# A change to a kernel

A Trainium2 kernel in Tile for eight cores. Each change is traced through the code before it is run; then its result is given, and at the end why.

## The inputs

From the reference program:

~~~python
D_MODEL = 1024
BATCH = 1
SEQ = 512
DEPTH = 1
CHUNK = 64
D_MIX = D_MODEL
RET_WIDTH = D_MIX // 2
RET_HEADS = 4
RET_HEAD_DIM = RET_WIDTH // RET_HEADS
POOL_WIDTH = D_MIX - RET_WIDTH
POOL_WINDOWS = (2, 4, 8, 16)
POOL_GROUPS = len(POOL_WINDOWS)
POOL_GROUP_WIDTH = POOL_WIDTH // POOL_GROUPS
D_IN = 4 * RET_WIDTH + POOL_WIDTH
ROPE_BASE = 10000.0
N_EXPERTS = 32
TOP_K = 4
D_FF_EXPERT = D_MODEL
SWIGLU_LIMIT = 7.0
SWIGLU_ALPHA = 1.702
MOE_BLOCK = 128
EPS = 1e-6
kernel_name = "hybrid_retention_pool_moe_block"
_drawn_inputs = setup_float32
def setup_float32(seed: int = 0) -> dict:
    key = jax.random.key(0)
    ks = jax.random.split(key, 16)
    f32 = jnp.float32
    L, E, D, F = DEPTH, N_EXPERTS, D_MODEL, D_FF_EXPERT
    return {
        "x": jax.random.normal(ks[0], (BATCH, SEQ, D), f32),
        "norm_mix_w": 1.0 + 0.02 * jax.random.normal(ks[1], (L, D), f32),
        "w_in": jax.random.normal(ks[2], (L, D, D_IN), f32) * D ** -0.5,
        "ret_norm_w": 1.0 + 0.02 * jax.random.normal(ks[3], (L, RET_WIDTH), f32),
        "w_pool": jax.random.normal(ks[4], (L, POOL_GROUPS, POOL_GROUP_WIDTH, POOL_GROUP_WIDTH), f32) * POOL_GROUP_WIDTH ** -0.5,
        "pool_scale": 1.0 + 0.02 * jax.random.normal(ks[5], (L, POOL_WIDTH), f32),
        "w_out": jax.random.normal(ks[6], (L, D_MIX, D), f32) * D_MIX ** -0.5,
        "norm_ffn_w": 1.0 + 0.02 * jax.random.normal(ks[7], (L, D), f32),
        "w_router": jax.random.normal(ks[8], (L, D, E), f32) * D ** -0.5,
        "b_router": 0.01 * jax.random.normal(ks[9], (L, E), f32),
        "w_gu": jax.random.normal(ks[10], (L, E, D, 2 * F), f32) * D ** -0.5,
        "b_gu": 0.02 * jax.random.normal(ks[11], (L, E, 2 * F), f32),
        "w_down": jax.random.normal(ks[12], (L, E, F, D), f32) * F ** -0.5,
        "b_down": 0.02 * jax.random.normal(ks[13], (L, E, D), f32),
        "norm_final_w": 1.0 + 0.02 * jax.random.normal(ks[14], (D,), f32),
    }
def setup_float32(seed=0):
    import zlib
    import numpy as np
    out = dict(_drawn_inputs(seed))
    spreads = {}
    factors = {'ret_norm_w': 3.325, 'b_gu': 6.197, 'b_down': 7.044, 'norm_final_w': 2.87}
    for name, (base, spread) in spreads.items():
        noise = np.random.default_rng([zlib.crc32(name.encode()), seed]).standard_normal(out[name].shape)
        drawn = base * np.exp(spread * noise) if base else spread * noise
        out[name] = __import__('jax').numpy.asarray(drawn.astype(out[name].dtype))
    for name, factor in factors.items():
        out[name] = (out[name] * factor).astype(out[name].dtype)
    return out
def setup_inputs():
    return {k: jnp.asarray(v).astype(jnp.bfloat16) for k, v in setup_float32(0).items()}
~~~

## The kernel

This version passes the check below.

~~~python
import numpy as np
import ml_dtypes
from concourse import bass, mybir
BF = mybir.dt.bfloat16
H16 = mybir.dt.float16
I32 = mybir.dt.int32
F32 = mybir.dt.float32
AF = mybir.ActivationFunctionType
OP = mybir.AluOpType
G8 = [list(range(8))]
EPS = 1e-6
CAP = 104
NWU, NWD, NW2 = 14, 8, 8
DEPTH = 4
def input_shard_spec():
    e8 = ("core_a", "core_b", "hbm")
    return {
        "w_gu": (None, e8, None, None),
        "b_gu": (None, e8, None),
        "w_down": (None, e8, None, None),
    }
def _tables():
    half = 64
    inv = 10000.0 ** (-np.arange(half) / half)
    rope = np.zeros((2, 128, 2, 512), np.float32)
    mask = np.zeros((8, 128, 4, 256), np.float32)
    band = np.zeros((8, 128, 4, 128), np.float32)
    selx = np.zeros((8, 128, 2, 2, 2, 32), np.float32)
    for s in range(2):
        tok = np.concatenate([np.arange(256) + 256 * s, np.arange(256) + 256 * (1 - s)])
        ang = (tok[:, None].astype(np.float32) * inv[None, :].astype(np.float32)).astype(np.float64)
        c, sn = np.cos(ang).T, np.sin(ang).T
        rope[s, :64, 0] = c
        rope[s, 64:, 0] = c
        rope[s, :64, 1] = sn
        rope[s, 64:, 1] = -sn
    for pid in range(8):
        h, s = pid // 2, pid % 2
        gam = 1.0 - 2.0 ** (-5.0 - h)
        tok = np.concatenate([np.arange(256) + 256 * s, np.arange(256) + 256 * (1 - s)])
        m, n = tok[:, None], tok[None, :256]
        d = np.where(m // 64 <= n // 64, gam ** np.abs(n - m), 0.0) * 128 ** -0.5
        mask[pid] = d.reshape(4, 128, 256).transpose(1, 0, 2)
        w = (2, 4, 8, 16)[h]
        src = {0: 0, 1: 3, 2: 1, 3: 0}
        dst = {0: 0, 1: 0, 2: 1, 3: 1}
        for i in range(4):
            m = tok[src[i] * 128:src[i] * 128 + 128][:, None]
            n = tok[dst[i] * 128:dst[i] * 128 + 128][None, :]
            b = np.where((m <= n) & (m > n - w), 1.0 / np.minimum(n + 1, w), 0.0)
            band[pid, :, i] = b - (m == n)
        for sg in range(2):
            lh = 0 if sg == s else 1
            for a in range(2):
                for t in range(16):
                    selx[pid, t * 8 + pid, sg, lh, a, a * 16 + t] = 1.0
    k = np.arange(128)
    con = np.zeros((128, 7, 128), np.float32)
    con[:, 6] = (k[:, None] % 64 == k[None, :] % 64) / 1024.0
    con[:, 0] = np.eye(128)
    con[:, 1] = (k[:, None] <= k[None, :])
    con[:, 2] = np.arange(128)[None, :] + 1
    for r in range(8):
        for t in range(16):
            for a in range(2):
                con[r * 16 + t, 3, ((r % 2) * 2 + a) * 32 + a * 16 + t] = 1.0
            for j in range(4):
                con[r * 16 + t, 4 + j // 2, (j % 2) * 64 + j * 16 + t] = 1.0
    return rope[:, :64], mask, band, selx.reshape(8, 128, 8, 32), con
def kernel(tc, ins, outs):
    nc = tc.nc
    f16 = np.float16
    rope_np, mask_np, band_np, selx_np, con_np = _tables()
    rope_d = nc.inline_tensor(rope_np.astype(f16), "rope_t")
    mask_d = nc.inline_tensor(mask_np.astype(f16), "mask_t")
    band_d = nc.inline_tensor(band_np.astype(f16), "band_t")
    selx_d = nc.inline_tensor(selx_np.astype(f16), "selx_t")
    con_d = nc.inline_tensor(con_np.astype(f16), "con_t")
    pid = nc.partition_id()
    h = pid // 2
    s = pid % 2
    s1 = 1 - s
    x, w_in, w_out = ins["x"], ins["w_in"], ins["w_out"]
    out = outs[0]
    V, S, P_, TE = nc.vector, nc.scalar, nc.gpsimd, nc.tensor
    def after(inst, prev, why):
        tc.add_manual_dep(inst.ins, prev.ins.name, mybir.DependencyInfo(mybir.DependencyClass.Sync, mybir.DependencyReason.DATA), reason=why)
    with tc.sbuf_pool(name="cst", bufs=1) as cp, \
            tc.sbuf_pool(name="wu", bufs=NWU) as wup, \
            tc.sbuf_pool(name="wd", bufs=NWD) as wdp:
        def T(shape, dt, name):
            return cp.tile(shape, dt, name=name)
        pa_cm = tc.sbuf_pool(name="pa", bufs=1)
        ap = pa_cm.__enter__()
        def A(shape, dt, name):
            return ap.tile(shape, dt, name=name)
        xa = A([128, 4, 1024], BF, "xa")
        win = [A([128, 8, 128], BF, f"win{b}") for b in range(5)]
        wn = [w_[:].bitcast(H16) for w_ in win]
        con = T([128, 7, 128], H16, "con")
        ident, tri, iota = con[:, 0], con[:, 1], con[:, 2]
        identb = T([128, 128], BF, "identb")
        ones = T([128, 128], BF, "ones")
        inv128 = A([128, 128], BF, "inv128")
        hsum = T([128, 128], F32, "hsum")
        rope = A([128, 2, 512], H16, "rope")
        mask = A([128, 4, 256], H16, "mask")
        band = A([128, 4, 128], H16, "band")
        selx = A([128, 8, 32], H16, "selx")
        small = A([10, 128], BF, "small")
        bgr = A([64, 128], BF, "bgr")
        wpool = A([128, 128], BF, "wpool")
        wr = A([128, 8, 32], BF, "wr")
        br = A([1, 32], BF, "br")
        nrow = A([1, 2, 1024], BF, "nrow")
        wfn = A([128, 512], BF, "wfn")
        wfl = T([128, 512], BF, "wfl")
        bdn = T([32, 1024], BF, "bdn")
        wo = A([128, 2, 1024], BF, "wo")
        epsc = T([128, 1], F32, "epsc")
        warm = T([128, 512], BF, "warm")
        V.memset(warm[:], 0.0)
        V.memset(epsc[:], EPS)
        one1 = T([128, 1], F32, "one1")
        V.memset(one1[:], 1.0)
        V.memset(ones[:], 1.0)
        V.memset(inv128[:], 1.0 / 128.0)
        S.preload_act_table_set("natural_log_exp_and_others")
        D = nc.sync.dma_start
        D2 = nc.scalar.dma_start
        def load_win(b):
            D(out=win[b][:], in_=w_in[0, :, bass.ds(h * 128 + b * 512, 128)].rearrange("(j p) c -> p j c", p=128))
        def load_x(t):
            st = s if t < 2 else s1
            D(out=xa[:, t], in_=x[0, bass.ds(st * 256 + (t % 2) * 128, 128), :])
        D(out=con[:, 0], in_=con_d[:, 0])
        D2(out=small[0:8, :], in_=ins["norm_mix_w"][0].rearrange("(a p) -> a p", p=128))
        D(out=wr[:].rearrange("p (f c) n -> p f (c n)", f=2), in_=ins["w_router"][0].rearrange("(f p c) n -> p f (c n)", f=2, p=128))
        load_x(0)
        D2(out=small[8:9, :], in_=ins["pool_scale"][0:1, bass.ds(h * 128, 128)])
        D2(out=small[9:10, :], in_=ins["ret_norm_w"][0:1, bass.ds(h * 128, 128)])
        load_x(1)
        load_win(1)
        load_x(2)
        load_x(3)
        load_win(0)
        D(out=rope[0:64], in_=rope_d[bass.ds(s, 1)].rearrange("o p a t -> (o p) a t"))
        load_win(2)
        load_win(4)
        D(out=mask[:], in_=mask_d[bass.ds(pid, 1)].rearrange("o p a t -> (o p) a t"))
        load_win(3)
        D(out=band[:], in_=band_d[bass.ds(pid, 1)].rearrange("o p a t -> (o p) a t"))
        D(out=wpool[:], in_=ins["w_pool"][0, bass.ds(h, 1)].rearrange("o p t -> (o p) t"))
        for kd in range(2):
            D(out=wo[:, kd], in_=w_out[0, bass.ds(h * 128 + kd * 512, 128), :])
        D(out=selx[:], in_=selx_d[bass.ds(pid, 1)].rearrange("o p a t -> (o p) a t"))
        D(out=con[:, 1:7], in_=con_d[:, 1:7])
        D(out=nrow[:, 0], in_=ins["norm_ffn_w"][0:1, :])
        D(out=nrow[:, 1], in_=ins["norm_final_w"][:].rearrange("(o c) -> o c", o=1))
        D(out=br[:], in_=ins["b_router"][0:1, :])
        D(out=bgr[:], in_=ins["b_gu"][0].rearrange("e (b p) -> (e b) p", p=128))
        D(out=bdn[:], in_=ins["b_down"][0])
        wu, wd = {}, {}
        seq = []
        for e in range(4):
            seq += [("u", e, g, gl) for g in range(4) for gl in range(2)]
            seq += [("q" if e == 3 else "d", e, g, 0) for g in range(4)]
        chain = []
        pools = {}
        def ring(kd, e, g, gl):
            i = g * 2 + gl
            return pools["late"] if (kd == "u" and ((e == 1 and i >= 6) or (e == 2 and i < NW2 - 2))) else wup
        def load(n):
            for _ in range(n):
                if not seq:
                    return
                kd, e, g, gl = seq.pop(0)
                if kd == "d":
                    t = wdp.tile([128, 2, 1024], BF, name="wd")
                    src = ins["w_down"][0, e, g * 256:g * 256 + 256, :].rearrange("(j p) c -> p j c", p=128)
                    wd[e, g] = t
                else:
                    t = ring(kd, e, g, gl).tile([128, 8, 256], BF, name="wu")
                    src = ins["w_gu"][0, e] if kd == "u" else ins["w_down"][0, e]
                    c0 = gl * 1024 + g * 256
                    src = src[:, c0:c0 + 256].rearrange("(j p) c -> p j c", p=128)
                    if kd == "u":
                        wu[e, g, gl] = t
                    else:
                        wd[e, g] = t
                nj = src.shape[1] // 2
                for b in range(2):
                    i = D(out=t[:, b * nj:b * nj + nj], in_=src[:, b * nj:b * nj + nj])
                    if len(chain) >= DEPTH:
                        after(i, chain[-DEPTH], "weight pacing")
                    chain.append(i)
        load(8 + 4 + 6)
        mrec = T([128, 2, 1024], BF, "mrec")
        h2all = T([128, 4, 2, 512], H16, "h2all")
        gsel = T([128, 4, 4], H16, "gsel")
        rec = [T([128, 4, 256], BF, f"rec{q}") for q in range(4)]
        fall = [T([128, 8, 256], BF, f"fall{c}") for c in range(2)]
        cm = tc.collective(replica_groups=G8, shared_outs=[t[:] for t in [mrec, h2all, gsel] + rec + fall], sems=9)
        cc = cm.__enter__()
        sems = cc.sems
        def bcast(n, dst, src, **kw):
            return cc.remote_dma_broadcast_einops(dst, src, remote_sem=sems[n], **kw)
        cols = T([128, 10], F32, "cols")
        bgc = T([128, 64], F32, "bgc")
        x1h = T([128, 512], BF, "x1h")
        x1l = T([128, 512], BF, "x1l")
        gT = T([32, 64], BF, "gT")
        rank = T([128, 4, 4], H16, "rank")
        cnt = T([1, 4], I32, "cnt")
        V.tensor_copy(out=identb[:], in_=ident)
        psum_cm = tc.psum_pool(name="psa", bufs=1)
        pp = psum_cm.__enter__()
        pst_cm = tc.psum_pool(name="pst", bufs=2)
        pt = pst_cm.__enter__()
        banks = [pp.tile([128, 512], F32, name=f"bank{i}") for i in range(6)]
        if True:
            turn = [0]
            for t in banks:
                V.memset(t[:], 0.0)
            def ps():
                turn[0] += 1
                return banks[turn[0] % 6]
            def tp(dt):
                return pt.tile([128, 512], F32, name="tp")[:].bitcast(dt)
            def heat(n):
                for i in range(n):
                    TE.matmul(banks[5][:], warm[:, 0:128], warm[:], start=True, stop=True)
            ms_cm = tc.manual_schedule(engines={mybir.EngineType.PE, mybir.EngineType.Activation, mybir.EngineType.DVE, mybir.EngineType.Pool})
            ms_cm.__enter__()
            heat(9)
            pc = tp(BF)
            TE.transpose(pc[:, 0:10], small[:], identb[0:10, 0:10])
            V.tensor_copy(out=cols[:], in_=pc[:, 0:10])
            heat(4)
            xT = A([128, 8, 512], H16, "xT")
            ms = A([128, 4], F32, "ms")
            lnm = A([128, 4], F32, "lnm")
            rstd = A([128, 4], F32, "rstd")
            xn = A([128, 2, 1024], H16, "xn")
            nwb = cols[:, 0:8].unsqueeze(2).broadcast_to([128, 8, 128])
            tps = {}
            def square(t, eng):
                if eng is S:
                    S.activation(out=xn[:, t % 2].bitcast(BF), in_=xa[:, t], func=AF.Square, accum_out=ms[:, t:t + 1])
                else:
                    V.scalar_tensor_tensor(out=xn[:, t % 2].bitcast(BF), in0=xa[:, t], scalar=1.0, in1=xa[:, t], op0=OP.mult, op1=OP.mult, accum_out=ms[:, t:t + 1])
            def lnexp(t):
                S.activation(out=lnm[:, t:t + 1], in_=ms[:, t:t + 1], func=AF.Ln, bias=epsc[:], scale=1.0 / 1024)
                S.activation(out=rstd[:, t:t + 1], in_=lnm[:, t:t + 1], func=AF.Exp, scale=-0.5)
            def scale_x(t):
                V.tensor_scalar(out=xn[:, t % 2], in0=xa[:, t], scalar1=rstd[:, t:t + 1], scalar2=None, op0=OP.mult)
            def turn_x(t):
                tps[t] = tp(H16)
                for j in range(8):
                    TE.transpose(tps[t][:, j * 128:j * 128 + 128], xn[:, t % 2, j * 128:j * 128 + 128], ident)
            def evac_x(t, eng):
                dst, src = xT[:, :, t * 128:t * 128 + 128], tps[t].rearrange("p (j c) -> p j c", j=8)
                (S.copy if eng is S else V.tensor_copy)(out=dst, in_=src)
            def fold(b, eng, j0=0, j1=8):
                eng.tensor_tensor(out=wn[b][:, j0:j1], in0=win[b][:, j0:j1], in1=nwb[:, j0:j1], op=OP.mult)
            def norm_rows():
                for i, dst in enumerate((wfn, wfl)):
                    acc = ps()
                    for hf in range(2):
                        TE.matmul(acc[hf * 64:hf * 64 + 64, :], ones[0:1, 0:64], nrow[:, i, hf * 512:hf * 512 + 512],
                                  start=True, stop=True, tile_position=(0, hf * 64))
                    S.copy(out=dst[:], in_=acc[:])
            qT = A([128, 256], BF, "qT")
            kT = A([128, 512], BF, "kT")
            v = A([128, 4, 128], BF, "v")
            p = A([128, 4, 128], BF, "p")
            def proj_T(acc, b, c0, n):
                for j in range(8):
                    TE.matmul(acc[:, c0:c0 + n], wn[b][:, j, :], xT[:, j, c0:c0 + n], start=j == 0, stop=j == 7)
            def rope_apply(acc, c0, n, dst, nm):
                c = A([128, n], F32, nm + "c")
                r = A([128, n], F32, nm + "s")
                sl = slice(c0, c0 + n)
                V.tensor_tensor(out=c[:], in0=acc[:, sl], in1=rope[:, 0, sl], op=OP.mult)
                V.tensor_tensor(out=r[0:64], in0=acc[64:128, sl], in1=rope[64:128, 1, sl], op=OP.mult)
                V.tensor_tensor(out=r[64:128], in0=acc[0:64, sl], in1=rope[0:64, 1, sl], op=OP.mult)
                V.tensor_tensor(out=dst, in0=c[:], in1=r[:], op=OP.add)
            def natural(acc, b, tiles):
                for t in tiles:
                    for j in range(8):
                        TE.matmul(acc[:, t * 128:t * 128 + 128], xT[:, j, t * 128:t * 128 + 128], wn[b][:, j, :], start=j == 0, stop=j == 7)
            sT = A([128, 4, 256], BF, "sT")
            sg = A([128, 256], F32, "sg")
            gw = A([128, 256], F32, "gw")
            osq = A([128, 256], BF, "osq")
            orr = A([128, 256], F32, "orr")
            mine = A([128, 2, 256], BF, "mine")
            pl = A([128, 256], BF, "pl")
            kacc, lacc, qacc, vacc, gacc, pacc = banks[0], banks[1], banks[2], banks[3], banks[4], banks[5]
            def score(m):
                acc = (banks[0], banks[1])[m % 2]
                TE.matmul(acc[:, 0:256], kT[:, m * 128:m * 128 + 128], qT[:], start=True, stop=True)
                V.tensor_tensor(out=sT[:, m], in0=acc[:, 0:256], in1=mask[:, m], op=OP.mult)
            square(0, S)
            lnexp(0)
            square(1, S)
            lnexp(1)
            scale_x(0)
            turn_x(0)
            heat(2)
            fold(1, P_)
            scale_x(1)
            evac_x(0, V)
            turn_x(1)
            heat(2)
            evac_x(1, V)
            square(2, S)
            square(3, V)
            lnexp(2)
            lnexp(3)
            proj_T(kacc, 1, 0, 256)
            fold(0, P_)
            scale_x(2)
            turn_x(2)
            scale_x(3)
            turn_x(3)
            evac_x(2, V)
            S.copy(out=rope[64:128, 0], in_=rope[0:64, 0])
            S.activation(out=rope[64:128, 1], in_=rope[0:64, 1], func=AF.Copy, scale=-1.0)
            evac_x(3, S)
            rope_apply(kacc, 0, 256, kT[:, 0:256], "k")
            proj_T(qacc, 0, 0, 256)
            fold(2, P_)
            proj_T(lacc, 1, 256, 256)
            rope_apply(qacc, 0, 256, qT[:], "q")
            rope_apply(lacc, 256, 256, kT[:, 256:512], "l")
            natural(vacc, 2, (0, 1, 2, 3))
            S.copy(out=v[:].rearrange("p a b -> p (a b)"), in_=vacc[:])
            fold(4, P_)
            score(0)
            score(1)
            natural(pacc, 4, (0, 1, 3))
            S.copy(out=p[:, 0:2].rearrange("p a b -> p (a b)"), in_=pacc[:, 0:256])
            S.copy(out=p[:, 3], in_=pacc[:, 384:512])
            score(2)
            score(3)
            fold(3, P_, 0, 4)
            fold(3, V, 4, 8)
            proj_T(gacc, 3, 0, 256)
            oT = banks[2]
            for m in range(4):
                TE.matmul(oT[:, 0:256], v[:, m], sT[:, m], start=m == 0, stop=m == 3)
            pq = banks[3]
            TE.matmul(pq[:, 0:128], p[:, 0], band[:, 0], start=True, stop=False)
            TE.matmul(pq[:, 0:128], p[:, 3], band[:, 1], start=False, stop=True)
            TE.matmul(pq[:, 128:256], p[:, 1], band[:, 2], start=True, stop=False)
            TE.matmul(pq[:, 128:256], p[:, 0], band[:, 3], start=False, stop=True)
            S.activation(out=osq[:], in_=oT[:, 0:256], func=AF.Square)
            V.tensor_copy(out=pl[:], in_=pq[:, 0:256])
            S.activation(out=sg[:], in_=gacc[:, 0:256], func=AF.Exp, scale=-1.0)
            V.tensor_scalar(out=gw[:], in0=gacc[:, 0:256], scalar1=cols[:, 9:10], scalar2=None, op0=OP.mult)
            V.tensor_scalar(out=sg[:], in0=sg[:], scalar1=1.0e18, scalar2=None, op0=OP.min)
            oms = banks[0]
            TE.matmul(oms[:, 0:256], inv128[:], osq[:], start=True, stop=True)
            pm = banks[1]
            TE.matmul(pm[:, 0:256], wpool[:], pl[:], start=True, stop=True)
            heat(4)
            S.activation(out=orr[:], in_=oms[:, 0:256], func=AF.Ln, bias=epsc[:])
            S.activation(out=sg[:], in_=sg[:], func=AF.Ln, bias=one1[:])
            V.scalar_tensor_tensor(out=orr[:], in0=orr[:], scalar=0.5, in1=sg[:], op0=OP.mult, op1=OP.add)
            S.activation(out=mine[:, 1], in_=pm[:, 0:256], func=AF.Copy, scale=cols[:, 8:9])
            V.tensor_tensor(out=gw[:], in0=gw[:], in1=oT[:, 0:256], op=OP.mult)
            S.activation(out=orr[:], in_=orr[:], func=AF.Exp, scale=-1.0)
            V.tensor_tensor(out=mine[:, 0], in0=gw[:], in1=orr[:], op=OP.mult)
            par = A([128, 2, 1024], BF, "par")
            for a in range(2):
                for hf in range(2):
                    acc = banks[a * 2 + hf]
                    for kd in (1, 0):
                        TE.matmul(acc[:], mine[:, kd, a * 128:a * 128 + 128], wo[:, kd, hf * 512:hf * 512 + 512], start=kd == 1, stop=kd == 0)
                    if hf == 0:
                        S.copy(out=par[:, a, 0:512], in_=acc[:])
                    else:
                        V.tensor_copy(out=par[:, a, 512:1024], in_=acc[:])
            i = bcast(0, mrec[:], par[:], rearrange="R (t S) a f -> S (R t) a f", sizes={"S": 8})
            cc.wait_inc(sems[0], i, acquire=[mrec[:]])
            turn[0] = 3
            norm_rows()
            V.tensor_copy(out=hsum[:], in_=con[:, 6])
            bt = tp(BF)
            TE.transpose(bt[:, 0:64], bgr[:], identb[0:64, 0:64])
            bv = bgc[:].rearrange("p (e g k f) -> p e k g f", e=4, g=4, k=2)
            bs = bt[:, 0:64].rearrange("p (e k g f) -> p e k g f", e=4, k=2, g=4)
            for e in range(4):
                V.tensor_copy(out=bv[:, e, 0], in_=bs[:, e, 0])
                V.tensor_scalar(out=bv[:, e, 1], in0=bs[:, e, 1], scalar1=1.0, scalar2=None, op0=OP.add)
            x1 = A([128, 512], F32, "x1")
            x1p = ps()
            blocks = [(hf, sg_) for hf in range(2) for sg_ in range(2)]
            for lh in range(2):
                for a in range(2):
                    for b, (hf, sg_) in enumerate(blocks):
                        TE.matmul(x1p[b * 32:b * 32 + 32, :], selx[:, sg_ * 4 + lh * 2 + a, :], xa[:, lh * 2 + a, hf * 512:hf * 512 + 512],
                                  start=lh + a == 0, stop=False, tile_position=(0, b * 32))
            for a in range(2):
                for b, (hf, sg_) in enumerate(blocks):
                    c0 = (sg_ * 2 + a) * 32
                    TE.matmul(x1p[b * 32:b * 32 + 32, :], con[:, 3, c0:c0 + 32], mrec[:, a, hf * 512:hf * 512 + 512],
                              start=False, stop=a == 1, tile_position=(0, b * 32))
            sq = A([128, 512], BF, "sq")
            ssq = A([128, 1], F32, "ssq")
            S.activation(out=sq[:], in_=x1p[:], func=AF.Square, accum_out=ssq[:])
            V.tensor_copy(out=x1[:], in_=x1p[:])
            mp = ps()
            TE.matmul(mp[:, 0:1], hsum[:], ssq[:], start=True, stop=True)
            r1 = A([128, 1], F32, "r1")
            S.activation(out=r1[:], in_=mp[:, 0:1], func=AF.Ln, bias=epsc[:])
            S.activation(out=r1[:], in_=r1[:], func=AF.Exp, scale=-0.5)
            h2 = A([128, 512], H16, "h2")
            V.scalar_tensor_tensor(out=h2[:], in0=x1[:], scalar=r1[:], in1=wfn[:], op0=OP.mult, op1=OP.mult)
            ih = 0
            for hf in range(2):
                ih += bcast(1, h2all[:, :, hf, :], h2[hf * 64:hf * 64 + 64, :], repeat="R (j p) f -> S (R p) j f", sizes={"j": 4, "p": 16})
            ht = tp(H16)
            for c in range(4):
                TE.transpose(ht[:, c * 128:c * 128 + 128], h2[:, c:512:4], ident)
            h2T = A([128, 4, 2, 64], H16, "h2T")
            V.tensor_copy(out=h2T[:].rearrange("p a b c -> p (a b c)"), in_=ht[:, 0:512])
            lg = ps()
            for c in range(4):
                for hf in range(2):
                    TE.matmul(lg[0:64, 0:32], h2T[:, c, hf, :], wr[:, hf * 4 + c, :], start=c + hf == 0, stop=False)
            TE.matmul(lg[0:64, 0:32], ones[0:1, 0:64], br[:], start=False, stop=True)
            top = A([64, 8], F32, "top")
            V.max(out=top[:], in_=lg[0:64, 0:32])
            nmx = A([64, 1], F32, "nmx")
            V.tensor_scalar(out=nmx[:], in0=top[:, 0:1], scalar1=-1.0, scalar2=None, op0=OP.mult)
            ex = A([64, 32], F32, "ex")
            last_exp = S.activation(out=ex[:], in_=lg[0:64, 0:32], func=AF.Exp, bias=nmx[:])
            after(S.preload_act_table_set("sigmoid_and_others"), last_exp, "table order")
            gm = A([64, 32], F32, "gm")
            gs = A([64, 1], F32, "gs")
            V.scalar_tensor_tensor(out=gm[:], in0=lg[0:64, 0:32], scalar=top[:, 3:4], in1=ex[:], op0=OP.is_ge, op1=OP.mult, accum_out=gs[:])
            V.reciprocal(out=gs[:], in_=gs[:])
            gates = A([64, 32], H16, "gates")
            V.tensor_scalar(out=gates[:], in0=gm[:], scalar1=gs[:], scalar2=None, op0=OP.mult)
            ig = bcast(2, gsel[:], gates[:], rearrange="R (j p) (S e) -> S (R p) j e", sizes={"j": 4, "S": 8})
            cc.wait_inc(sems[2], ig, acquire=[gsel[:]])
            cc.wait_inc(sems[1], ih, acquire=[h2all[:]])
            heat(10)
            gt = tp(H16)
            TE.transpose(gt[0:32, 0:64], gates[:], ident[0:64, 0:64])
            V.tensor_copy(out=gT[:], in_=gt[0:32, 0:64])
            bd = ps()
            for hf in range(2):
                TE.matmul(bd[hf * 64:hf * 64 + 64, :], gT[:], bdn[:, hf * 512:hf * 512 + 512], start=True, stop=True, tile_position=(0, hf * 64))
            xb = x1
            V.tensor_tensor(out=xb[:], in0=x1[:], in1=bd[:], op=OP.add)
            S.copy(out=x1h[:], in_=xb[:])
            P_.tensor_tensor(out=x1l[:], in0=xb[:], in1=x1h[:], op=OP.subtract)
            mk = A([128, 4, 4], BF, "mk")
            V.tensor_scalar(out=mk[:], in0=gsel[:], scalar1=0.0, scalar2=None, op0=OP.is_gt)
            rk = ps()
            rk3 = rk[:, 0:16].rearrange("p (j e) -> p j e", j=4)
            TE.matmul(rk3, tri, mk[:], start=True, stop=False)
            for j in range(3):
                TE.matmul(rk3[:, j + 1:4, :], ones[:], mk[:, j:j + 1, :].broadcast_to([128, 3 - j, 4]), start=False, stop=j == 2)
            ct = ps()
            for j in range(4):
                TE.matmul(ct[:, 0:4], ones[:], mk[:, j, :], start=j == 0, stop=j == 3)
            V.tensor_tensor(out=rank[:], in0=rk3, in1=mk[:], op=OP.mult)
            V.tensor_scalar(out=cnt[:], in0=ct[0:1, 0:4], scalar1=1.0, scalar2=float(CAP), op0=OP.max, op1=OP.min)
        ms_cm.__exit__(None, None, None)
        pa_cm.__exit__(None, None, None)
        with tc.sbuf_pool(name="wu2", bufs=NW2) as wup2, tc.sbuf_pool(name="pb", bufs=2) as bp, tc.sbuf_pool(name="pt2", bufs=1) as ap2, \
                tc.manual_schedule(engines={mybir.EngineType.PE, mybir.EngineType.Activation, mybir.EngineType.DVE}):
            pools["late"] = wup2
            load(NW2 + 4)
            selp, upp, dnp = banks[0:2], banks[2:4], banks[4:6]
            GT, Y, regs = {}, {}, {}
            def reg(e):
                n = TE.value_load(cnt[0:1, e:e + 1], min_val=1, max_val=CAP)
                regs[e] = TE.shape_register(e)
                TE.move_shape([regs[e]], [[(1, n)]])
            def dyn(apx, e):
                return apx.shape_from_register(regs[e]) if e in regs else apx
            onehot = {}
            def plan(e):
                Pm = bp.tile([128, 4, CAP], BF, name="P")
                V.tensor_tensor(out=Pm[:], in0=iota[:, 0:CAP].unsqueeze(1).broadcast_to([128, 4, CAP]),
                                in1=rank[:, :, e].unsqueeze(2).broadcast_to([128, 4, CAP]), op=OP.is_equal)
                Pg = bp.tile([128, 4, CAP], H16, name="Pg")
                P_.tensor_tensor(out=Pg[:], in0=Pm[:],
                                 in1=gsel[:, :, e].unsqueeze(2).broadcast_to([128, 4, CAP]), op=OP.mult)
                onehot[e] = (Pm, Pg)
            def select(e):
                Pm = onehot[e][0]
                xg = bp.tile([128, 8, CAP], BF, name="xg")
                for q in range(2):
                    acc = selp[q]
                    for kb in range(4):
                        for j in range(4):
                            TE.matmul(dyn(acc[:, kb * CAP:kb * CAP + CAP], e), h2all[:, j, q, kb * 128:kb * 128 + 128],
                                      dyn(Pm[:, j, :], e), start=j == 0, stop=j == 3)
                    S.copy(out=xg[:, q * 4:q * 4 + 4, :].rearrange("p a b -> p (a b)"), in_=acc[:, 0:4 * CAP])
                return xg
            def up_mm(e, g, xg, fill):
                a3 = upp[g % 2][:, 0:4 * CAP].rearrange("p (a b) -> p a b", a=4)
                for gl in range(2):
                    for f in range(2):
                        for j in range(8):
                            TE.matmul(dyn(a3[:, gl * 2 + f, :], e), wu[e, g, gl][:, j, f * 128:f * 128 + 128], dyn(xg[:, j, :], e),
                                      start=j == 0, stop=j == 7)
                        if fill:
                            fill.pop(0)()
                load(2)
                t4 = bp.tile([128, 4, CAP], BF, name="t4")
                sg_ = bp.tile([128, 2, CAP], BF, name="sig")
                bias = bgc[:, e * 16 + g * 4:e * 16 + g * 4 + 4].unsqueeze(2).broadcast_to([128, 4, CAP])
                V.tensor_tensor(out=t4[:], in0=a3, in1=bias, op=OP.add)
                V.tensor_scalar(out=t4[:, 0:2], in0=t4[:, 0:2], scalar1=7.0, scalar2=None, op0=OP.min)
                sgi = S.activation(out=sg_[:], in_=t4[:, 0:2], func=AF.Sigmoid, scale=1.702)
                return t4, sg_, sgi
            def up_mid(t4):
                V.tensor_scalar(out=t4[:, 2:4], in0=t4[:, 2:4], scalar1=8.0, scalar2=-6.0, op0=OP.min, op1=OP.max)
                V.tensor_tensor(out=t4[:, 2:4], in0=t4[:, 2:4], in1=t4[:, 0:2], op=OP.mult)
            def up(e, xg, fill):
                act = bp.tile([128, 8, CAP], BF, name="act")
                prev = None
                def flush():
                    pt4, psg, pg = prev
                    V.tensor_tensor(out=act[:, pg * 2:pg * 2 + 2, :], in0=pt4[:, 2:4], in1=psg[:], op=OP.mult)
                for g in range(4):
                    t4, sg_, sgi = up_mm(e, g, xg, fill)
                    if prev:
                        flush()
                    up_mid(t4)
                    if g == 1 and e < 3:
                        plan(e + 1)
                    prev = (t4, sg_, g)
                flush()
                return act, sgi
            def gtrans(e):
                Pg = onehot[e][1]
                gt_ = tp(H16)
                for j in range(4):
                    TE.transpose(gt_[0:CAP, j * 128:j * 128 + 128], Pg[:, j, :], ident)
                g_ = T([CAP, 4, 128], H16, f"GT{e}")
                S.copy(out=g_[:].rearrange("p a b -> p (a b)"), in_=gt_[0:CAP, 0:512])
                GT[e] = g_
            def down(e, act):
                yt = bp.tile([128, 8, CAP], BF, name="yt")
                for f0, f1 in ((0, 6), (6, 8)):
                    for b in range(2):
                        for f in range(f0, f1):
                            for d in range(4):
                                db = b * 4 + d
                                TE.matmul(dyn(dnp[b][:, d * CAP:d * CAP + CAP], e), wd[e, f // 2][:, f % 2, db * 128:db * 128 + 128],
                                          dyn(act[:, f, :], e), start=f + d == 0, stop=f == 7, skip_group_check=True)
                for b in range(2):
                    S.copy(out=yt[:, b * 4:b * 4 + 4, :].rearrange("p a b -> p (a b)"), in_=dnp[b][:, 0:4 * CAP])
                load(4)
                return yt
            def ytrans(e, yt):
                yp = tp(BF)
                for db in range(8):
                    TE.transpose(yp[0:CAP, db * 128:db * 128 + 128], yt[:, db, :], identb[:])
                y = T([CAP, 1024], BF, f"y{e}")
                V.tensor_copy(out=y[:], in_=yp[0:CAP, :])
                Y[e] = y
            def scatter(n, es):
                hf, j = n // 4, n % 4
                acc = pt.tile([128, 512], F32, name="tp")
                dst = part0[:, j, hf * 512:hf * 512 + 512]
                ident_add = es == (2,) and j % 2
                if ident_add:
                    TE.matmul(acc[:], identb[:], dst, start=True, stop=False)
                for i, e in enumerate(es):
                    TE.matmul(acc[:], GT[e][:, j, :], Y[e][:, hf * 512:hf * 512 + 512], start=i == 0 and not ident_add, stop=i == len(es) - 1)
                if es == (2,) and not ident_add:
                    V.tensor_tensor(out=dst, in0=acc[:], in1=dst, op=OP.add)
                elif j % 2:
                    S.copy(out=dst, in_=acc[:])
                else:
                    V.tensor_copy(out=dst, in_=acc[:])
            def where(q):
                hf, c = q // 2, q % 2
                return hf, slice(hf * 64, hf * 64 + 64), slice(c * 256, c * 256 + 256), fins[c]
            def pre(q):
                hf, rows, cs, fin = where(q)
                for i, t in enumerate((x1h, x1l)):
                    TE.matmul(fin[rows, 0:256], identb[:, rows], t[:, cs], start=i == 0, stop=False, tile_position=(0, hf * 64))
            fins = selp
            part0 = ap2.tile([128, 4, 1024], BF, name="part0")
            plan(0)
            reg(0)
            xg = select(0)
            yts = {}
            for e in range(4):
                nop = lambda: None
                sc = [lambda n=n: scatter(n, (0, 1) if e == 2 else (2,)) for n in range(8)]
                if e == 0:
                    fill = []
                elif e == 1:
                    fill = [nop] * 3 + [lambda: ytrans(0, yts[0])]
                elif e == 2:
                    fill = [nop] * 3 + [lambda: ytrans(1, yts[1]), nop] + sc
                else:
                    scatter(0, (2,))
                    scatter(1, (2,))
                    fill = []
                    for c in sc[2:]:
                        fill += [nop, c]
                act, sgi = up(e, xg, fill)
                if e < 3:
                    reg(e + 1)
                    xg = select(e + 1)
                    gtrans(e)
                    if e == 2:
                        gtrans(3)
                    yts[e] = down(e, act)
                if e == 2:
                    ytrans(2, yts[2])
            sq2 = ap2.tile([128, 512], BF, name="sq2")
            s2 = ap2.tile([128, 4], F32, name="s2")
            V.memset(s2[:], 0.0)
            scb = [[pt.tile([128, 512], F32, name="tp") for _ in range(2)], upp]
            mp = dnp[0]
            def finish(q, inc):
                cc.wait_inc(sems[3 + q], inc, acquire=[rec[q][:]])
                hf, rows, cs, fin = where(q)
                for j in range(4):
                    TE.matmul(fin[rows, 0:256], con[:, 4 + j // 2, (j % 2) * 64:(j % 2) * 64 + 64], rec[q][:, j, :],
                              start=False, stop=j == 3, tile_position=(0, hf * 64))
                S.activation(out=sq2[rows, cs], in_=fin[rows, 0:256], func=AF.Square, accum_out=s2[rows, q:q + 1])
                TE.matmul(mp[:, 0:1], hsum[:], s2[:, q:q + 1], start=q == 0, stop=q == 3)
            parts, incs = {}, {}
            def dn_mm(q, fs):
                for f in fs:
                    TE.matmul(dnp[q % 2][0:CAP, 0:256], act[:, f, :], wd[3, q][:, f, :], start=f == 0, stop=f == 7)
            def combine(q):
                yq = bp.tile([CAP, 256], BF, name="yq")
                S.copy(out=yq[:], in_=dnp[q % 2][0:CAP, 0:256])
                return yq
            def send(q, yq):
                part = bp.tile([128, 4, 256], BF, name="part")
                cq = slice(q * 256, q * 256 + 256)
                for b in range(2):
                    bank = scb[q % 2][b]
                    b3 = bank[:].rearrange("p (a c) -> p a c", a=2)
                    ident_add = b == 0 and q == 3
                    if ident_add:
                        TE.matmul(b3, identb[:], part0[:, 0:2, cq], start=True, stop=False, skip_group_check=True)
                    for jj in range(2):
                        TE.matmul(b3[:, jj], GT[3][:, b * 2 + jj, :], yq[:], start=jj == 0 and not ident_add, stop=jj == 1, skip_group_check=True)
                    if ident_add:
                        i = S.copy(out=part[:, 0:2, :], in_=b3)
                    else:
                        V.tensor_tensor(out=part[:, 2 * b:2 * b + 2, :], in0=b3, in1=part0[:, 2 * b:2 * b + 2, cq], op=OP.add)
                if q == 3:
                    after(S.preload_act_table_set("natural_log_exp_and_others"), i, "table order")
                incs[q] = bcast(3 + q, rec[q][:], part[:], rearrange="R (S p) j f -> S (R p) j f", sizes={"S": 8})
            dn_mm(0, range(6))
            for q in range(4):
                pre(q)
            dn_mm(0, (6, 7))
            yq0 = combine(0)
            dn_mm(1, range(8))
            yq1 = combine(1)
            send(0, yq0)
            dn_mm(2, range(8))
            yq2 = combine(2)
            send(1, yq1)
            dn_mm(3, range(8))
            yq3 = combine(3)
            send(2, yq2)
            send(3, yq3)
            for q in range(4):
                finish(q, incs[q])
            r_ = ap2.tile([128, 1], F32, name="r2")
            S.activation(out=r_[:], in_=mp[:, 0:1], func=AF.Ln, bias=epsc[:])
            S.activation(out=r_[:], in_=r_[:], func=AF.Exp, scale=-0.5)
            fo = ap2.tile([128, 512], BF, name="fo")
            for c in range(2):
                cs = slice(c * 256, c * 256 + 256)
                V.scalar_tensor_tensor(out=fo[:, cs], in0=fins[c][:, 0:256], scalar=r_[:], in1=wfl[:, cs], op0=OP.mult, op1=OP.mult)
                i = bcast(7 + c, fall[c][:], fo[:, cs], repeat="R p f -> S p R f")
            for c in range(2):
                cc.wait_inc(sems[7 + c], i, acquire=[fall[c][:]])
                for hf in range(2):
                    eng = nc.sync if hf == 0 else nc.scalar
                    c0 = hf * 512 + c * 256
                    eng.dma_start(out=out[0, :, c0:c0 + 256].rearrange("(q r) c -> q r c", r=8), in_=fall[c][hf * 64:hf * 64 + 64])
        cm.__exit__(None, None, None)
        pst_cm.__exit__(None, None, None)
        psum_cm.__exit__(None, None, None)
~~~

## The check

Each version is built for the chip and then run in the instruction-level simulator with its race detector on. The run must end, and the outputs must be finite and agree with the reference within bounds. A version can fail by a data race, a semaphore race, a deadlock, NaN or inf, wrong values, a read of memory that it has not written, or a refusal by the build. The simulator fills memory that was never written with NaN and refuses most reads of bytes that still belong to an earlier tile. Tile gives a tile its slot at its first write; tiles of one tag take their slots in the order in which the code first writes them, while other ready work may be reordered; a deadlock over slots is found when the kernel is built.

## Change 1, to the kernel above

~~~diff
--- before.py
+++ after.py
@@ -1,6 +1,7 @@
 import numpy as np
 import ml_dtypes
 from concourse import bass, mybir
+from concourse.libnrt import PhysicalAddress, get_dma_mask_from_physical, logical_to_physical_core_id
 BF = mybir.dt.bfloat16
 H16 = mybir.dt.float16
 I32 = mybir.dt.int32
@@ -407,9 +408,9 @@
                     c0 = (sg_ * 2 + a) * 32
                     TE.matmul(x1p[b * 32:b * 32 + 32, :], con[:, 3, c0:c0 + 32], mrec[:, a, hf * 512:hf * 512 + 512],
                               start=False, stop=a == 1, tile_position=(0, b * 32))
-            sq = A([128, 512], BF, "sq")
+            sq = xn[:, 0, 0:512].bitcast(BF)
             ssq = A([128, 1], F32, "ssq")
-            S.activation(out=sq[:], in_=x1p[:], func=AF.Square, accum_out=ssq[:])
+            S.activation(out=sq, in_=x1p[:], func=AF.Square, accum_out=ssq[:])
             V.tensor_copy(out=x1[:], in_=x1p[:])
             mp = ps()
             TE.matmul(mp[:, 0:1], hsum[:], ssq[:], start=True, stop=True)
@@ -633,7 +634,6 @@
                     TE.matmul(fin[rows, 0:256], con[:, 4 + j // 2, (j % 2) * 64:(j % 2) * 64 + 64], rec[q][:, j, :],
                               start=False, stop=j == 3, tile_position=(0, hf * 64))
                 S.activation(out=sq2[rows, cs], in_=fin[rows, 0:256], func=AF.Square, accum_out=s2[rows, q:q + 1])
-                TE.matmul(mp[:, 0:1], hsum[:], s2[:, q:q + 1], start=q == 0, stop=q == 3)
             parts, incs = {}, {}
             def dn_mm(q, fs):
                 for f in fs:
@@ -675,22 +675,42 @@
             yq3 = combine(3)
             send(2, yq2)
             send(3, yq3)
-            for q in range(4):
-                finish(q, incs[q])
-            r_ = ap2.tile([128, 1], F32, name="r2")
+            def total(q):
+                TE.matmul(mp[:, 0:1], hsum[:], s2[:, q:q + 1], start=q == 0, stop=q == 3)
+            finish(0, incs[0])
+            finish(1, incs[1])
+            total(0)
+            finish(2, incs[2])
+            total(1)
+            finish(3, incs[3])
+            total(2)
+            total(3)
+            r_ = T([128, 1], F32, "r2")
             S.activation(out=r_[:], in_=mp[:, 0:1], func=AF.Ln, bias=epsc[:])
             S.activation(out=r_[:], in_=r_[:], func=AF.Exp, scale=-0.5)
-            fo = ap2.tile([128, 512], BF, name="fo")
+            fo = T([128, 512], BF, "fo")
             for c in range(2):
                 cs = slice(c * 256, c * 256 + 256)
                 V.scalar_tensor_tensor(out=fo[:, cs], in0=fins[c][:, 0:256], scalar=r_[:], in1=wfl[:, cs], op0=OP.mult, op1=OP.mult)
-                i = bcast(7 + c, fall[c][:], fo[:, cs], repeat="R p f -> S p R f")
+        def route(src, dst, node):
+            a, b = (logical_to_physical_core_id(k, node, trn_type="TRN2") for k in (src, dst))
+            return get_dma_mask_from_physical(a, b), PhysicalAddress.from_phys(b)
+        for arm in tc.SwitchCoreId([mybir.EngineType.Pool], n=256):
+            me, node = arm.logical, arm.node_id_4
+            root, rank_ = me - me % 8, me % 8
+            mask_, to = route(me, root, node)
             for c in range(2):
-                cc.wait_inc(sems[7 + c], i, acquire=[fall[c][:]])
-                for hf in range(2):
-                    eng = nc.sync if hf == 0 else nc.scalar
-                    c0 = hf * 512 + c * 256
-                    eng.dma_start(out=out[0, :, c0:c0 + 256].rearrange("(q r) c -> q r c", r=8), in_=fall[c][hf * 64:hf * 64 + 64])
+                cc.remote_dma(fall[c][:, rank_, :], fo[:, c * 256:c * 256 + 256], remote_sem=sems[7 + c],
+                              pid=to.pnc, routing_id=to.rid, dma_engine_mask=mask_)
+            if rank_ == 0:
+                n = sum(bin(route(root + k, root, node)[0]).count("1") for k in range(8))
+                for c in range(2):
+                    cc.wait_inc(sems[7 + c], n, acquire=[fall[c][:]])
+        for c in range(2):
+            for hf in range(2):
+                eng = nc.sync if hf == 0 else nc.scalar
+                c0 = hf * 512 + c * 256
+                eng.dma_start(out=out[0, :, c0:c0 + 256].rearrange("(q r) c -> q r c", r=8), in_=fall[c][hf * 64:hf * 64 + 64])
         cm.__exit__(None, None, None)
         pst_cm.__exit__(None, None, None)
         psum_cm.__exit__(None, None, None)
~~~

### Trace

1. The diff, hunk by hunk.
 - Imports: three names from `concourse.libnrt`.
 - `sq`: the pa tile [128,512] BF goes. In its place is `xn[:, 0, 0:512].bitcast(BF)`, written by the ScalarE Square.
 - `finish`: loses the matmul into `mp[:, 0:1]` (dnp[0], banks[4]).
 - Tail: `total(q)` carries that matmul, interleaved with `finish`. `r2` and `fo` move from `ap2` to the cst pool.
 - Final exchange: two `bcast` calls on sems[7], sems[8] become `cc.remote_dma` calls inside `tc.SwitchCoreId`. They target `fall[c][:, rank_, :]` of the group's root, and only rank 0 waits. The output DMAs remain on every core, now outside the inner pools.

2. `sq` as an alias. `xn` is [128,2,1024] H16, so the slice is 512 two-byte elements, and as BF it stays [128,512], the shape of `x1p`. Is live data overwritten? Slot 0 of `xn` is last read by `turn_x(2)`, whose transposes feed `evac_x(2, V)`, then the projections, then `mrec`, then `x1p`. The Square reads `x1p`, so it is downstream by data. `sq` has no reader; only `ssq` is used. The alias is legal and safe.

3. Space in the first phase. cst grows by `fo` 1024 and `r2` 32 bytes (padded), while pa loses 1024. The sum, per partition:
 - wu 14×4096 = 57344 and wd 8×4096 = 32768.
 - cst before: con 1792, identb and ones 512, hsum 512, wfl 1024, bdn 2048, warm 1024, epsc and one1 64, mrec 4096, h2all 8192, gsel 32, rec 8192, fall 8192, cols 64, bgc 256, x1h and x1l 2048, gT 128, rank and cnt 64, GT 4096, y 6144. Together 48480.
 - pa before: xa 8192, win 10240, inv128 256, rope to selx 5632, small/bgr/wpool 768, wr 512, br 64, nrow 4096, wfn 1024, wo 4096, xT 8192, ms/lnm/rstd 96, xn 4096, qT/kT/v/p 3584, six rope temporaries 6144, sT 2048, sg/gw/orr 3072, osq/pl 1024, mine 1024, par 4096, x1 2048, sq 1024, ssq/r1 64, h2/h2T 2048, top/nmx 64, ex/gm 256, gs/gates/mk 128. Together 73888.
 - Total before 212480; after 212480 + 1056 − 1024 = 212512. The Trainium skill's SBUF page gives about 208 KiB usable. It fits with about 300 bytes left, and the alias of `sq` is what makes it fit.

4. Space in the second phase. 57344 + 32768 + 49536 + wu2 32768 = 172416. pb is 2×10464 = 20928 and pt2 is now 8192 + 1024 + 32 = 9248. That makes 202592, which fits.

5. `total` and `mp`. PE order is now finish(0), finish(1), total(0), finish(2), total(1), finish(3), total(2), total(3). total(0) has start=True and clears the bits of dnp[0]; q = 1, 2, 3 add to column 0. Is dnp[0] still needed? Its last use is `dn_mm(2)`, read out by `combine(2)`, which precedes `send(1)` and all of `finish`. No other matmul opens a group in dnp[0] between the totals: the finish matmuls go to selp. The group stays intact.

6. What `total(q)` reads. `s2[:, q:q+1]` has 64 rows from the Square of finish(q) and 64 from `V.memset(s2[:], 0.0)`. total(0) after finish(1) reads column 0 only; finish(1) writes column 1. Each column is written before its total. PE then waits on ScalarE only for Squares whose own inputs are earlier in PE order, so no cycle forms.

7. fins. selp[0] holds q=0 on rows 0–63 and q=2 on rows 64–127; selp[1] holds q=1 and q=3. Taking out the mp matmul leaves finish(2)'s matmuls next to the Square of q=0 on one bank. Tile serializes two engines on one bank, and the quadrants differ as well. The final `V.scalar_tensor_tensor` has one PSUM tensor input, `wfl` in SBUF, and `r_` as pointer scalar: legal.

8. Lifetime of moved tiles. `fo` is read after the `with` that owned `ap2` closes. It is now in cst, which remains open, so no later tile takes its bytes. `fall` is also cst and listed in `shared_outs`. The PSUM pools close after the end.

9. Routing and layout. For me = 0: root 0, rank_ 0, a DMA to itself into `fall[c][:, 0, :]`. For me = 3: root 0, rank_ 3, slice 3. For me = 7: slice 7. For me = 13: root 8, rank_ 5. Source is [128,256] BF and destination [128,256] BF. The old repeat "R p f -> S p R f" put source rank R at the same index, and the output `(q r) c` with r=8 reads it unchanged. Eight disjoint slices cover `fall[c]` on the root, so there is no overlapping write.

10. Count of increments. The root waits for n, the sum of set mask bits of the eight routes. Could another increment meet the wait? sems[7] carries only c=0 messages and sems[8] only c=1; the earlier broadcasts use sems 0–6. Every sender sends each c once. The DMA page says each participating engine's last descriptor posts one strongly ordered +1 after its data, so a full popcount means all eight slices have landed. Whether `remote_dma` posts exactly one per mask bit is inside the builder and not printed. A smaller increment would hang, a larger one would open the wait early; the printed sum is consistent with one per engine.

11. Root's read. `cc.wait_inc(..., acquire=[fall[c][:]])` in the rank 0 arm is the local write that Tile records; the SP and ACT output DMAs read `fall[c]` afterwards, and a switch is scheduled as one unit. Those reads are ordered on the root. `remote_dma` reads `fo` after VectorE writes it, by Tile's dependency on `fo`.

12. Other ranks. On ranks 1–7 who writes `fall[c]`? Nobody: all eight destinations are the root's. Yet the output DMA runs there and copies unwritten SBUF, NaN in the simulator, into that core's `out`. Does it count? Before the change each core wrote the complete output, so each copy was a complete answer. Which core's `out` is compared is not printed, nor whether a plain DMA copy of unwritten bytes is refused in itself. The root's copy is complete. This suspicion stays open; if non-root copies count, NaN or an unwritten read follows with certainty.

13. Remote-write hazards. No DMA transpose exists in this kernel, so the crossbar hang in the Trainium skill's page on debugging hangs has no trigger. No sender waits on the root, and the root waits only on sends that depend on the earlier, unchanged exchanges, so there is no cycle. Waits removed on ranks 1–7 protected only their local read of `fall`.

14. Weighing. The alias, the space, the accumulation order, the lifetimes and the layout close. The riskiest access is the output DMA of `fall` on ranks 1–7, never written there; next is the popcount. On the root, `cc.wait_inc(sems[7 + c], n, acquire=[fall[c][:]])` closes the read. The gather to one root is coherent if the root's output is the answer. The forecast is a pass, with NaN from the non-root copies as the main alternative.

Verdict before the run: it passes the check (chance of passing: 66 in 100).

### Result

The version read memory that it had not written, or went out of bounds.

~~~text
concourse.bass_interp.WorkerFailure: Worker process crashed during simulation: 3 (exit code 1), 4 (exit code 1), 5 (exit code 1), 6 (exit code 1), 7 (exit code 1), 8 (exit code 1)
Worker 3 raised RuntimeError: Attempt to read data for sbuf tensor fall0_235 (id: 59) accessed memory that's uninitialized
(The other workers' errors are in this exception's `raised`, and on stderr.)
~~~

## Trying a fix

Step 12 found it: only the root's `fall[c]` is a destination. The message's `fall0_235` is `fall[0]`, read by the unconditional output DMA; worker 3 reports it. The root arm's `wait_inc` fills no peer's tile, so the output DMAs belong in that arm, on Pool, its listed engine.

~~~diff
--- before.py
+++ after.py
@@ -707,9 +707,7 @@
                 for c in range(2):
                     cc.wait_inc(sems[7 + c], n, acquire=[fall[c][:]])
-        for c in range(2):
-            for hf in range(2):
-                eng = nc.sync if hf == 0 else nc.scalar
-                c0 = hf * 512 + c * 256
-                eng.dma_start(out=out[0, :, c0:c0 + 256].rearrange("(q r) c -> q r c", r=8), in_=fall[c][hf * 64:hf * 64 + 64])
+                    for hf in range(2):
+                        c0 = hf * 512 + c * 256
+                        P_.dma_start(out=out[0, :, c0:c0 + 256].rearrange("(q r) c -> q r c", r=8), in_=fall[c][hf * 64:hf * 64 + 64])
         cm.__exit__(None, None, None)
         pst_cm.__exit__(None, None, None)
~~~

Only rank 0 now reads `fall`, and each read waits for its own arm's count n, so no unwritten tile is touched. The other cores leave `out` unwritten: if the check compares every core's copy, NaN follows. The popcount n per semaphore is also still unproved, because the first fault may have hidden it. Both weigh heavily, so the pass is little better than even. Chance of passing: 56 in 100.

The patched version passed the check.

The pass confirms that the rank 0 arm can hold the output DMAs on Pool, that the count `n` is met on the root, and that the other cores' `out` need not be written. It was not run on a chip. The patch cures the fault for the check. It gives up issuing the output from `nc.sync` and `nc.scalar`, and the seven other cores no longer write `out`. A rank test around the DMAs after the switch is another place, untested.

## Why change 1 failed

The deciding rule is the check's own, here for a plain DMA copy: its read of SBUF memory that the version has not written fails, whether or not the copied bytes are compared later. The join does not help: it can delay a later read of `fall`, but it supplies no bytes.

In the first kernel `bcast(7 + c, fall[c][:], fo[:, cs], ...)` pushed all eight slices to every core, which gave the same reads their data. By the code, the root reads only bytes that the eight sends write.

On a chip. Only the checker objects to this; by the code and the pages no harm to the result on a chip follows (not run).

The trace in hindsight. Step 12 found the place, "Nobody: all eight destinations are the root's", then left it open because it was not printed "whether a plain DMA copy of unwritten bytes is refused in itself". The check's text prints it: a version fails by "a read of memory that it has not written". Step 12 also ties the unwritten read to whether "non-root copies count"; it follows either way. Step 14 then turned a read that was certain on seven cores into a forecast of a pass. Its premise, "if the root's output is the answer", is borne out by the patched version, but it could not excuse the read.

Step 11 calls `cc.wait_inc` "the local write that Tile records". It executes nothing and supplies no bytes; it makes later accesses wait for the count. Step 7 puts the matmuls of `finish(2)` next to the Square of q=0; in fact `total(0)` stands before them in PE order and reads the `s2` column which that Square writes, so the Square has ended by then. This slip does not touch the failure.

To carry over. When a broadcast to all cores becomes a gather to one root, check every read of the receive buffer that still runs on the other cores: each needs a write, local or from a peer, that fills that core's own buffer, or the same rank test as the wait.
